# A change to a kernel

A Trainium2 kernel in raw Bass. Each change is traced through the code before it is run; then its result is given, and at the end why.

## The inputs

From the reference program:

~~~python
D_MODEL = 1024
BATCH = 1
SEQ = 512
DEPTH = 1
HEAD_DIM = 64
ROPE_THETA = 10000.0
RMS_EPS = 1e-6
NEG_INF = -1e30
BLOCK = 128
A_Q_HEADS = 8
A_KV_HEADS = 2
A_GROUP = A_Q_HEADS // A_KV_HEADS
WINDOW = 128
A_Q_WIDTH = A_Q_HEADS * HEAD_DIM
A_KV_WIDTH = A_KV_HEADS * HEAD_DIM
HY_WIDTH = D_MODEL // 2
HY_ORDER = 2
HY_DIRS = 2
HY_SHORT = 3
HY_BANDS = 16
HY_POS_DIM = 1 + 2 * HY_BANDS
HY_FILTER_HIDDEN = 64
HY_DECAY_TARGET = 1e-2
HY_FAST_PCT = 0.3
HY_SLOW_PCT = 1.5
C_HEADS = 4
C_WIDTH = C_HEADS * 2 * HEAD_DIM
N_BRANCH = 3
IN_SIZES = (A_Q_WIDTH, A_KV_WIDTH, A_KV_WIDTH, (HY_ORDER + 1) * HY_WIDTH, C_WIDTH, C_WIDTH, C_WIDTH, N_BRANCH * D_MODEL)
IN_COLS = sum(IN_SIZES)
IN_SPLITS = tuple(sum(IN_SIZES[:i + 1]) for i in range(len(IN_SIZES) - 1))
D_FF = -(-8 * D_MODEL // (3 * 256)) * 256
N_HEADS = D_MODEL // HEAD_DIM
N_FOX_HEADS = N_HEADS // 2
N_SB_HEADS = N_HEADS - N_FOX_HEADS
FOX_WIDTH = N_FOX_HEADS * HEAD_DIM
SB_WIDTH = N_SB_HEADS * HEAD_DIM
def setup_inputs(seed=0):
    out = dict(first_inputs(seed))
    for name, value in second_inputs(seed + 1).items():
        if name != "x":
            out[name + "_2"] = value
    return out
def setup_inputs(seed=0):
    import zlib
    import numpy as np
    out = dict(_drawn_inputs(seed))
    spreads = {}
    factors = {'sink_a': 8.0,
     'qn_a': 8.0,
     'kn_a': 8.0,
     'lam_q2': 2.769,
     'conv_b_2': 5.77,
     'subln_c': 3.019,
     'conv_b': 2.951,
     'filt_f1': 2.914,
     'filt_f2': 3.016,
     'fox_out_g_2': 3.291,
     'sb_out_g_2': 3.264,
     'ffn_norm_g_2': 2.796}
    for name, (base, spread) in spreads.items():
        noise = np.random.default_rng([zlib.crc32(name.encode()), seed]).standard_normal(out[name].shape)
        drawn = base * np.exp(spread * noise) if base else spread * noise
        out[name] = jnp.asarray(drawn.astype(out[name].dtype))
    for name, factor in factors.items():
        out[name] = (out[name] * factor).astype(out[name].dtype)
    return out
~~~

## The kernel

This version passes the check below. Parts that the changes do not touch are left out, as marked.

~~~python
import math
import numpy as np
import concourse.bass as bass
from concourse import mybir
F32 = mybir.dt.float32
F32R = mybir.dt.float32r
ALU = mybir.AluOpType
ACT = mybir.ActivationFunctionType
AX = mybir.AxisListType
S = 512
D = 1024
NEG = -1e30
EPS = 1e-6
LAM0 = 0.2
RAW, HL, LA = 3, 3, 2
def vec_layout():
    names = [
        ("g1", 8), ("g2", 8), ("g3", 8), ("g4", 8), ("cw", 36), ("cb", 12), ("hd", 8), ("gfox", 4), ("gsb", 4),
        ("cw2", 132), ("cb2", 44), ("subln", 1), ("sink", 8), ("fb", 1), ("b1", 1), ("f1", 1), ("b2", 1), ("f2", 1),
        ("qna", 64), ("kna", 64), ("qnc", 64), ("knc", 64), ("lq1", 64), ("lk1", 64), ("lq2", 64), ("lk2", 64),
        ("ident", 128), ("one", 1), ("half", 1), ("mhalf", 8), ("cos", 256), ("sin", 256),
        ("w1", 64), ("w2", 64),
# ... lines 23 to 28 left out
def groups():
    out = []
    for i in range(3):
        out.append(("hy%d" % i, 8, 512, "feat"))
    out += [("gB0", 8, 512, "feat"), ("gB1", 8, 512, "feat"), ("qa", 8, 512, "tok"), ("kva", 8, 256, "tok"),
            ("bB0", 4, 512, "feat"), ("bB1", 4, 512, "feat"), ("qc", 8, 512, "tok"), ("kc", 8, 512, "tok"),
# ... lines 35 to 37 left out
    for i in range(11):
        out.append(("up%d" % i, 8, 512, "feat"))
    out += [("dn0", 22, 512, "tok"), ("dn1", 22, 512, "tok")]
    out += [("sq", 8, 512, "feat"), ("sk", 8, 512, "feat"), ("fl", 8, 128, "feat"), ("sv", 8, 512, "tok"),
            ("fq", 8, 512, "feat"), ("fk", 8, 512, "feat"), ("fv", 8, 512, "tok"),
            ("xo0", 8, 512, "tok"), ("xo1", 8, 512, "tok")]
    for i in range(11):
        out.append(("vp%d" % i, 8, 512, "feat"))
    out += [("vd0", 22, 512, "tok"), ("vd1", 22, 512, "tok")]
    return out
def slot_table():
    table, offs, o = {}, [], 0
    for name, nk, n, mode in groups():
        first = len(offs)
        for _ in range(nk // 2):
            offs.append((o, 2 * n))
            o += 128 * 2 * n
        table[name] = (first, nk // 2, n, mode)
    return table, offs, o
class Item:
    def __init__(self, eng, fn, after, sem=None):
        self.eng, self.fn, self.after, self.sem = eng, fn, after, sem
        self.used, self.value = False, 0
def flat(xs):
    for x in xs:
        if x is None:
            continue
        if isinstance(x, (list, tuple)):
            yield from flat(x)
        else:
            yield x
class Queues:
    IN_ORDER = ("vector", "scalar", "gpsimd")
    ENGINES = ("tensor", "vector", "scalar", "gpsimd", "sync")
    def __init__(self, nc):
        self.nc = nc
        self.q = {e: [] for e in self.ENGINES}
        self.sem = {e: nc.alloc_semaphore("done_" + e) for e in self.ENGINES[:4]}
        self.dma_count = {}
    def put(self, eng, fn, after):
        it = Item(eng, fn, list(flat(after)))
        if eng in self.IN_ORDER and self.q[eng]:
            it.after.append(self.q[eng][-1])
        for a in it.after:
            a.used = True
        self.q[eng].append(it)
        return it
    def dma(self, eng, out, in_, sem, after):
        it = Item(eng, lambda e: e.dma_start(out, in_), list(flat(after)), sem)
        for a in it.after:
            a.used = True
        n = self.dma_count.get(id(sem), 0) + 16
        self.dma_count[id(sem)] = n
        it.value = n
        self.q[eng].append(it)
        return it
    def last(self, *engs):
        return [self.q[e][-1] for e in engs if self.q[e]]
    def number(self):
        for e in self.ENGINES[:4]:
            n = 0
            for it in self.q[e]:
                if it.sem is None and it.used:
                    n += 1
                    it.value = n
    def run(self, name, eng):
        seen = {}
        for it in self.q[name]:
# ... lines 106 to 110 left out
            for k, (v, sem) in need.items():
                if seen.get(k, 0) < v:
                    eng.wait_ge(sem, v)
                    seen[k] = v
            ins = it.fn(eng)
            if it.sem is not None:
                ins.then_inc(it.sem, 16)
            elif it.used:
                ins.then_inc(self.sem[name], 1)
def build(nc, d, out):
    B0 = 16512
    VEC, NV = vec_layout()
    TABLE, OFFS, _ = slot_table()
    def sb(name, kb, shape, dt=F32):
        return nc.alloc_sbuf_tensor_at(name, shape, dt, offset=B0 + int(kb * 1024))
    AR = 75
# ... lines 127 to 132 left out
    ps = [nc.alloc_psum_tensor(f"ps{i}", [128, 512], F32) for i in range(8)]
    bank_free = [[] for _ in range(8)]
    Q = Queues(nc)
    def V(fn, *after):
        return Q.put("vector", fn, after)
    def A(fn, *after):
        return Q.put("scalar", fn, after)
    def G(fn, *after):
        return Q.put("gpsimd", fn, after)
    def P(fn, *after):
        return Q.put("tensor", fn, after)
    def sem(name):
        return nc.alloc_semaphore(name)
    def load(out_, in_, s, *after, eng="sync"):
        return Q.dma(eng, out_, in_, s, after)
    def col(name, i=0, n=1, p=128):
        o, _ = VEC[name]
        return vec[0:p, o + i:o + i + n]
# ... lines 151 to 154 left out
    dma_tok, hi_tok, lo_tok, pe_tok = {}, {}, {}, {}
    n_slots = len(OFFS)
    state = {"dma": 0, "split": 0}
    def raw_view(i):
        o, w = OFFS[i]
        return d["ws"][o:o + 128 * w].rearrange("(p c) -> p c", p=128), w
    def issue_dma(upto):
        while state["dma"] < min(upto, n_slots):
            i = state["dma"]
            src, w = raw_view(i)
            dma_tok[i] = load(wraw[i % RAW][:, 0:w], src, s_raw[i % RAW],
                              lo_tok[i - RAW] if i >= RAW else None)
            state["dma"] += 1
# ... lines 168 to 184 left out
    background, deferred = [], []
    def later(n, fn):
        deferred.append([n, fn])
    def flush():
        for x in sorted(deferred, key=lambda x: x[0]):
            x[1]()
        deferred.clear()
    def tick():
        for x in deferred:
            x[0] -= 1
        due = [x for x in deferred if x[0] <= 0]
        deferred[:] = [x for x in deferred if x[0] > 0]
        for x in due:
            x[1]()
    def pump(n=1):
        for _ in range(n):
            if background:
                try:
                    next(background[0])
                except StopIteration:
                    background.pop(0)
    def drain():
        while background:
            pump()
# ... lines 209 to 249 left out
    def mm(o, l, r, st, sp, *after):
        return P(lambda e: e.matmul(o, l, r, start=st, stop=sp), *after)
    def tr(o, i, *after, n=128):
        return P(lambda e: e.transpose(o, i, ident[0:n, 0:n] if n < 128 else ident), t_vec, *after)
    def split_out(hi, lo, src, scale, *after):
        a = A(lambda e: e.activation(hi, src, ACT.Copy, scale=scale), *after)
        v = V(lambda e: e.scalar_tensor_tensor(lo, src, scale, hi.bitcast(F32), ALU.mult, ALU.subtract), a)
        return v
    small = sb("small", 68 + (NV * 4 + 31) // 32 * 32 / 1024, [128, 64])
    assert NV * 4 + 64 * 4 <= 7 * 1024, NV
    h_ready = {}
    def hT(k):
        return hThi[:, k, :], hTlo[:, k, :]
    def half_square(x, i, half, junk, *after):
        return A(lambda e: e.activation(junk, x[:, i, half * 512:half * 512 + 512], ACT.Square,
                                        accum_out=small[:, 48 + 2 * i + half:49 + 2 * i + half]), *after)
    def row_rstd(i, halves):
        c = 48 + 2 * i
        g = G(lambda e: e.tensor_scalar(small[:, i:i + 1], small[:, c:c + 1], 1.0 / D, EPS, ALU.mult, ALU.add),
              halves[0], t_vec)
        g = G(lambda e: e.tensor_scalar(small[:, 4 + i:5 + i], small[:, c + 1:c + 2], 1.0 / D, small[:, i:i + 1],
                                        ALU.mult, ALU.add), halves[1], g)
        return G(lambda e: e.tensor_tensor(small[:, 8 + i:9 + i], small[:, 4 + i:5 + i], col("mhalf"), ALU.pow), g)
    def scaled_rows(x, xs, xs_free):
        toks = []
        def row(i, halves):
            r = row_rstd(i, halves)
            toks.append(V(lambda e: e.tensor_scalar(xs[:, i, :], x[:, i, :], small[:, 8 + i:9 + i], None, ALU.mult),
                          r, xs_free()))
        return row, toks
    def norm(xs, g, toks, h_free):
        for k in range(8):
            b = (4 + k) % 8
            for i in range(4):
                t = tr(ps[b][:, i * 128:(i + 1) * 128], xs[:, i, k * 128:(k + 1) * 128], toks[i], bank_free[b])
            v = split_out(hThi[:, k, :], hTlo[:, k, :], ps[b][:], col(g, k), t, h_free)
            bank_free[b] = [v]
            h_ready[k] = v
        turn[0] = 1
        return v
# ... lines 290 to 321 left out
    TWO_PI = 2 * math.pi
    MAGIC = 1.5 * 2 ** 23
    C1 = 6.28125
    C2 = TWO_PI - C1
    def sine(dst, src, b, f, t):
        t = V(lambda e: e.tensor_scalar(ma[0][:], src, col(b, p=64), col(f, p=64), ALU.add, ALU.mult), t)
        u = V(lambda e: e.tensor_scalar(ma[1][:], ma[0][:], 1 / TWO_PI, MAGIC, ALU.mult, ALU.add), t)
        u = V(lambda e: e.tensor_scalar(ma[2][:], ma[1][:], MAGIC, None, ALU.subtract), u)
        u = V(lambda e: e.scalar_tensor_tensor(ma[3][:], ma[2][:], -C1, ma[0][:], ALU.mult, ALU.add), u)
        u = V(lambda e: e.scalar_tensor_tensor(ma[1][:], ma[2][:], -C2, ma[3][:], ALU.mult, ALU.add), u)
        u = V(lambda e: e.tensor_scalar(ma[3][:], ma[1][:], 3.1415925, -3.1415925, ALU.min, ALU.max), u)
        return t, A(lambda e: e.activation(dst, ma[3][:], ACT.Sin), u)
# ... lines 334 to 344 left out
    def filters():
# ... lines 346 to 355 left out
        for o in range(2):
            f, b = w3v[:, 2 * o, :], w3v[:, 2 * o + 1, :]
            v = V(lambda e, b=b, f=f: e.tensor_tensor(ma[0][:], f, b, ALU.add), t_f, t_h2)
            v = V(lambda e, b=b, f=f: e.tensor_tensor(b, f, b, ALU.subtract), v)
            t_ws.append(V(lambda e, f=f: e.tensor_copy(f, ma[0][:]), v))
        ma_done.extend(Q.last("vector", "scalar", "tensor"))
        yield
        v1 = V(lambda e: e.tensor_tensor_reduce(et[0][:, 0:64], col("lq1", 0, 64), col("lk1", 0, 64), 1.0, 0.0, ALU.mult,
# ... lines 364 to 367 left out
        v = V(lambda e: e.tensor_tensor(small[:, 41:42], small[:, 39:40], small[:, 38:39], ALU.subtract), a)
        t_lam.append(V(lambda e: e.tensor_scalar(lam, small[:, 41:42], LAM0, None, ALU.subtract), v))
        yield
        sq_free = [None] * 4
        acc_free = None
        for o in range(2):
            td, acc_tok = [], acc_free
            for tt in range(4):
                now = []
                for j, dst in enumerate((fs, fd)):
# ... lines 378 to 382 left out
                    bank_free[b] = [v]
                    td.append(v)
                    i = 2 * (tt % 2) + j
                    a = A(lambda e, i=i, dst=dst, tt=tt: e.activation(sq[i][:], dst[:, tt, :], ACT.Square), v, x_done,
                          sq_free[i])
                    if tt == 0 and j == 1:
                        a = A(lambda e, i=i: e.activation(sq[i][0:1, :], sq[i - 1][0:1, :], ACT.Copy))
                    now.append(a)
                    if tt == 0 and j == 0:
                        continue
# ... lines 393 to 432 left out
    U = sb("U", AR + 64, [128, 4, 512])
    W = sb("W", AR + 72, [128, 4, 512])
# ... lines 435 to 442 left out
    def hyena():
        f_done.extend(Q.last("tensor", "vector", "scalar", "gpsimd"))
        t_inv = load(inv[0][:], d["ip"], s_inv, f_done)
        t_inv = load(inv[1][:], d["im"], s_inv, f_done)
        src, src_tok = vT, [u_tok[0, b] for b in range(4)]
        sd_free, tok_free, y_free = f_done, f_done, f_done
        sdt = [None] * 4
        def both(c, src, *after):
            lo_, hi_ = src[:, c, 0:256], src[:, c, 256:512][:, ::-1]
            g = G(lambda e: e.tensor_tensor(sd[:, c, 0:256], lo_, hi_, ALU.add), *after)
            v = V(lambda e: e.tensor_tensor(sd[:, c, 256:512], lo_, hi_, ALU.subtract), *after)
            sdt[c] = [g, v]
        for o in range(2):
            tk = []
            if o == 0:
                for c in range(4):
                    both(c, src, src_tok[c], sd_free)
            yield
            for tt in range(4):
# ... lines 462 to 465 left out
                bank_free[b] = [a]
                tk.append(a)
            sd_free = Q.last("tensor")
            yield
            yt = []
            for ft in range(4):
# ... lines 472 to 477 left out
                t0, t1 = tm[2 * (ft % 2)], tm[2 * (ft % 2) + 1]
                tm_free = yt[-2] if len(yt) >= 2 else y_free
                V(lambda e, bp=bp, cre=cre, ft=ft: e.tensor_tensor(U[:, ft, :], ps[bp][:], cre, ALU.mult), t, y_free)
                v1 = V(lambda e, bm=bm, cim=cim, t0=t0: e.tensor_tensor(t0[:], ps[bm][:], cim, ALU.mult), tm_free)
# ... lines 482 to 486 left out
                bank_free[bm] = [v3]
                yt.append(g)
                yield
            tok_free = Q.last("tensor")
            nt = []
            for c in range(4):
# ... lines 493 to 497 left out
                a = A(lambda e, c=c, o=o, src=src, z=z: e.activation(z[:], src[:, c, :], ACT.Copy,
                                                                     scale=col("hd", 4 * o + c)), Q.last("vector"))
                for ap, parts in ((s_, ((U, 0, 0), (U, 0, 1), (W, 1, 2), (W, 1, 3))),
                                  (d_, ((W, 1, 0), (W, 1, 1), (U, 0, 2), (U, 0, 3)))):
# ... lines 502 to 509 left out
                v = V(lambda e, c=c, g=g, z=z: e.tensor_tensor(g[:, c, :], g[:, c, :], z[:], ALU.mult), v,
                      u_tok[1 + o, c])
                nt.append(v)
                if o == 0:
                    both(c, g, v, sd_free)
                else:
                    a = A(lambda e, c=c: e.activation(obhi[:, c, :], x2T[:, c, :], ACT.Copy), v, y0_done)
# ... lines 517 to 527 left out
    for gidx in range(3):
        def evac(b, p, t, gidx=gidx):
            assert ma_done
            f = gidx * 4 + b
            dst = uT[gidx][:, b, :]
            a = A(lambda e: e.activation(dst, p[:], ACT.Identity, bias=col("cb", f), scale=col("cw", 12 + f)),
                  t, ma_done)
            v = V(lambda e: e.scalar_tensor_tensor(dst[:, 1:S], p[:, 0:S - 1], col("cw", f), dst[:, 1:S],
                                                   ALU.mult, ALU.add), a)
            v = V(lambda e: e.scalar_tensor_tensor(dst[:, 0:S - 1], p[:, 1:S], col("cw", 24 + f),
                                                   dst[:, 0:S - 1], ALU.mult, ALU.add), v)
            u_tok[gidx, b] = v
            return [v]
# ... lines 541 to 543 left out
    def gate_group(name, rate=1):
        i = gate_n[0] % 2
        gate_n[0] += 1
        def evac(b, p, t):
            a = A(lambda e: e.activation(gate[i][:, b, :], p[:], ACT.Tanh, scale=0.5), t, gate_free[i], x_done)
            gate_tok[i, b] = a
            return [a]
        gemm(name, hT, hready, evac, rate=rate)
        return i
# ... lines 553 to 561 left out
    def rope_tables():
        for gi, nm in enumerate(("qna", "kna", "qnc", "knc")):
            o, _ = VEC[nm]
            g0 = vec[:, o:o + 64].unsqueeze(1).to_broadcast([128, 4, 64])
            glo = vec[:, o:o + 32].unsqueeze(1).to_broadcast([128, 4, 32])
            ghi = vec[:, o + 32:o + 64].unsqueeze(1).to_broadcast([128, 4, 32])
            V(lambda e, gi=gi, g0=g0: e.tensor_tensor(rt[:, 2 * gi, :, :], cosv, g0, ALU.mult), hy_done, t_vec)
            V(lambda e, gi=gi, ghi=ghi: e.tensor_tensor(rt[:, 2 * gi + 1, :, 0:32], sinv[:, :, 0:32], ghi, ALU.mult))
            V(lambda e, gi=gi, glo=glo: e.tensor_tensor(rt[:, 2 * gi + 1, :, 32:64], sinv[:, :, 32:64], glo, ALU.mult))
            yield
    background.append(rope_tables())
    nsink = small[:, 24:32]
    t_nsink = V(lambda e: e.tensor_scalar(nsink, col("sink", 0, 8), -1.0, None, ALU.mult), hy_done)
# ... lines 575 to 578 left out
    PT = [sb(f"PT{i}", AR + (102.5, 104, 1.5)[i], [128, 384]) for i in range(3)]
# ... lines 580 to 595 left out
    def rope(b, p, t, H, ti, dst, toks, key):
        W = H * 64
# ... lines 598 to 613 left out
        tok = {}
        def scale():
            tok[0] = V(lambda e: e.tensor_tensor(hv(r), hv(r), rs_.unsqueeze(2).to_broadcast([128, H, 64]), ALU.mult),
                       g_rs)
            G(lambda e: e.tensor_tensor(o1, r2_, sa, ALU.mult), tok[0], tq_free[b % 2])
            tok[1] = G(lambda e: e.tensor_tensor(o2, r1, sb_, ALU.mult))
        def times_cos():
            tok[2] = V(lambda e: e.tensor_tensor(hv(q0), hv(r), cg, ALU.mult), tok[0], tp_free[b % 2])
        def add():
            tok[3] = V(lambda e: e.tensor_tensor(r, q0, q1, ALU.add), tok[2], tok[1])
            tp_free[b % 2] = tq_free[b % 2] = [tok[3]]
        def across():
            for j in range(nj):
                t = tr(ps[4 + b % 2][:, j * 128:(j + 1) * 128], r[:, j * 128:(j + 1) * 128], tok[3], bank_free[4 + b % 2])
            raw_free[b] = [t]
            a = A(lambda e: e.activation(dst[:, :, b * 128:(b + 1) * 128],
                                         ps[4 + b % 2][:, 0:W].rearrange("p (j t) -> p j t", j=nj), ACT.Copy), t, hy_done)
            bank_free[4 + b % 2] = [a]
            toks[key, b] = a
        steps.append((scale, times_cos, add))
        later(3 + b // 2, across)
        if b % 2:
            two = tuple(steps)
            steps.clear()
            def products():
                for i in range(2):
                    for step in two:
                        step[i]()
            def sums():
                for step in two:
                    step[2]()
            later(1 + b // 2, products)
            later(2 + b // 2, sums)
        return [done]
    ra = {}
    def evac_kva(b, p, t):
        a2 = A(lambda e: e.activation(va[:, b, :], p[:, 128:256], ACT.Copy), t, hy_done)
        return rope(b, p, t, 2, 1, kaT, ra, "k") + [a2]
# ... lines 652 to 654 left out
    def att_a():
        units = [(n, h) for n in range(4) for h in range(8)]
        info = {}
        while len(ra) < 8 or not b_done:
            yield
        ra_all = list(ra.values())
        def s1(u):
# ... lines 662 to 664 left out
            W = 128 * (k1 - k0 + 1)
# ... lines 666 to 668 left out
            T = T8[u % 4]
# ... lines 670 to 673 left out
            bank_free[b] = [v]
            a1 = A(lambda e: e.activation(T[:, 0:W], T[:, 0:W], ACT.Exp, bias=st[:, c:c + 1], scale=-1.0,
                                          accum_out=st[:, c + 2:c + 3]), v)
            a2 = A(lambda e: e.activation(st[:, c + 3:c + 4], col("sink", h), ACT.Exp, bias=st[:, c:c + 1]))
            info[u] = dict(k0=k0, W=W, T=T, c=c, tok=[a1, a2])
        def s1b(u):
            i = info[u]
            c, T, W = i["c"], i["T"], i["W"]
            v = V(lambda e: e.tensor_tensor(st[:, c + 4:c + 5], st[:, c + 2:c + 3], st[:, c + 3:c + 4], ALU.add),
                  i["tok"])
            v = V(lambda e: e.reciprocal(st[:, c + 5:c + 6], st[:, c + 4:c + 5]), v)
            i["tok"] = V(lambda e: e.tensor_scalar(T[:, 0:W], T[:, 0:W], st[:, c + 5:c + 6], None, ALU.mult), v)
        def s2(u):
            i = info[u]
            for k in range(i["W"] // 128):
                t = tr(ps[6][:, k * 128:(k + 1) * 128], i["T"][:, k * 128:(k + 1) * 128], i["tok"], bank_free[6])
            i["pt"] = t
            W = i["W"]
            prev = info[u - 3]["pv"] if u >= 3 else b_done
            a = A(lambda e: e.activation(PT[u % 3][:, 0:W], ps[6][:, 0:W], ACT.Copy), t, prev, hy_done)
            bank_free[6] = [a]
            i["ev"] = a
        def s3(u):
            n, h = units[u]
            i = info[u]
            j, base, kv = h % 4, 64 * (h // 4), h // 4
            nk = i["W"] // 128
            for k in range(nk):
                t = mm(ps[7][base:base + 64, j * 128:(j + 1) * 128], va[:, i["k0"] + k, kv * 64:kv * 64 + 64],
                       PT[u % 3][:, k * 128:(k + 1) * 128], k == 0, k == nk - 1, i["ev"], bank_free[7])
            i["pv"] = t
            if h == 7:
                hi = oahi[:, :, n * 128:(n + 1) * 128]
                lo = oalo[:, :, n * 128:(n + 1) * 128]
                src = ps[7][:].rearrange("p (j t) -> p j t", j=4)
                a = A(lambda e: e.activation(hi, src, ACT.Copy), t, hy_done)
                v = V(lambda e: e.tensor_tensor(lo, src, hi.bitcast(F32), ALU.subtract), a)
                bank_free[7] = [v]
                info["oa", n] = v
        for u in range(len(units) + 4):
            if 3 <= u < len(units) + 3:
                s2(u - 3)
            if u < len(units):
                s1(u)
            if 1 <= u <= len(units):
                s1b(u - 1)
            if u >= 4:
                s3(u - 4)
            yield
        oa_tok.extend(info["oa", n] for n in range(4))
    oa_tok = []
    def branch_group(name, gi, act, ready, half, first, rate=1):
        def evac(b, p, t):
            m = merged[:, 4 * half + b, :]
            gt = gate[gi][:, b, :]
            if first:
                v = V(lambda e: e.scalar_tensor_tensor(m, gt, 1.0, p[:], ALU.add, ALU.mult), t, gate_tok[gi, b],
                      hy_done)
                mtok[half, b] = v
                return [v]
            v = V(lambda e: e.scalar_tensor_tensor(gt, gt, 1.0, p[:], ALU.add, ALU.mult), t, gate_tok[gi, b])
            mtok[half, b] = G(lambda e: e.tensor_tensor(m, m, gt, ALU.add), v, mtok[half, b])
            return [v]
        gemm(name, act, ready, evac, rate=rate)
        gate_free[gi] = Q.last("vector", "gpsimd")
    background.append(att_a())
    for half in range(2):
        branch_group("bB%d" % half, half, lambda k: (obhi[:, k, :], oblo[:, k, :]), lambda k, b: ob_tok[0], half, True, rate=2)
    b_done.extend(Q.last("tensor"))
    rc = {}
    def evac_vc(b, p, t):
        a = A(lambda e: e.activation(vc[:, b, :], p[:], ACT.Copy), t, hy_done, tq_free[1])
        rc["v", b] = a
        return [a]
# ... lines 748 to 763 left out
    def att_c():
        units = [(n, h) for n in range(4) for h in range(4)]
        info = {}
        def s1(u):
# ... lines 768 to 772 left out
            for c in range(2):
# ... lines 774 to 780 left out
                a = A(lambda e, b=b, oo=oo, c=c: e.activation(P2[c][:], ps[b][:], ACT.Exp, bias=st[:, oo + 1:oo + 2],
                                                              scale=0.125, accum_out=st[:, oo + 2:oo + 3]), v, prev,
                      a_done)
                bank_free[b] = [a]
                la.append(a)
            info[u] = dict(P=P2, tok=la, o=o)
        def s1b(u):
            i = info[u]
            o, P2, h = i["o"], i["P"], units[u][1]
            v = V(lambda e: e.reciprocal(st[:, o + 3:o + 4], st[:, o + 10:o + 11]), i["tok"])
            v = V(lambda e: e.scalar_tensor_tensor(st[:, o + 4:o + 5], st[:, o + 3:o + 4], lam, st[:, o + 2:o + 3],
                                                   ALU.mult, ALU.mult), v, t_lam)
            V(lambda e: e.reciprocal(st[:, 16 + 4 * (units[u][0] % 2) + h:17 + 4 * (units[u][0] % 2) + h], st[:, o + 2:o + 3]))
            i["tok"] = V(lambda e: e.scalar_tensor_tensor(P2[0][:], P2[1][:], st[:, o + 4:o + 5], P2[0][:], ALU.mult,
                                                          ALU.add), v)
            i["rtok"] = i["tok"]
            i["P"] = P2[0]
        def s2(u):
            i = info[u]
            for k in range(4):
                t = tr(ps[6][:, k * 128:(k + 1) * 128], i["P"][:, k * 128:(k + 1) * 128], i["tok"], bank_free[6])
            i["pt"] = t
            a = A(lambda e: e.activation(PTc[u % 3][:], ps[6][:], ACT.Copy), t,
                  info[u - 3]["pv"] if u >= 3 else None, a_done)
            bank_free[6] = [a]
            i["ev"] = a
        def s3(u):
            n, h = units[u]
            i = info[u]
            for k in range(4):
                t = mm(ps[7][:, h * 128:(h + 1) * 128], PTc[u % 3][:, k * 128:(k + 1) * 128],
                       vc[:, k, h * 128:(h + 1) * 128], k == 0, k == 3, i["ev"], bank_free[7])
            i["pv"] = t
            if h == 3:
                hv = lambda ap: ap.rearrange("p (h d) -> p h d", h=4)
                r0 = st[:, 16 + 4 * (n % 2):20 + 4 * (n % 2)].unsqueeze(2).to_broadcast([128, 4, 128])
                v = V(lambda e: e.tensor_tensor(hv(ocs[:]), hv(ps[7][:]), r0, ALU.mult), t, i["rtok"], a_done,
                      Q.last("tensor"))
                bank_free[7] = [v]
                a = A(lambda e: e.activation(oc[:], ocs[:], ACT.Square), v, a_done)
                info["raw"] = (n, a)
        def s3b():
            n, a = info.pop("raw")
            hv = lambda ap: ap.rearrange("p (h d) -> p h d", h=4)
            v = V(lambda e: e.tensor_reduce(st[:, 100:104], hv(oc[:]), AX.X, ALU.add), a)
            g = G(lambda e: e.tensor_scalar(st[:, 104:108], st[:, 100:104], 1.0 / 128, EPS, ALU.mult, ALU.add), v)
            g = G(lambda e: e.tensor_tensor(st[:, 108:112], st[:, 104:108], col("mhalf", 0, 4), ALU.pow), g)
            g = G(lambda e: e.tensor_scalar(st[:, 112:116], st[:, 108:112], 1.0 - LAM0, 0.0, ALU.mult, ALU.add), g)
            info["ocs"] = (n, G(lambda e: e.tensor_tensor(hv(ocs[:]), hv(ocs[:]),
                                                          st[:, 112:116].unsqueeze(2).to_broadcast([128, 4, 128]),
                                                          ALU.mult), g))
        def s4():
            n, v = info.pop("ocs")
            for k in range(4):
                t = tr(ps[6][:, k * 128:(k + 1) * 128], ocs[:, k * 128:(k + 1) * 128], v, bank_free[6])
            src = ps[6][:].rearrange("p (j t) -> p j t", j=4)
            hi, lo = ochi[:, :, n * 128:(n + 1) * 128], oclo[:, :, n * 128:(n + 1) * 128]
            a = A(lambda e: e.activation(hi, src, ACT.Copy, scale=col("subln")), t, a_done)
            oc_tok[n] = V(lambda e: e.scalar_tensor_tensor(lo, src, col("subln"), hi.bitcast(F32), ALU.mult,
                                                           ALU.subtract), a)
            bank_free[6] = [oc_tok[n]]
        for u in range(len(units) + 6):
            if 2 <= u < len(units) + 2:
                s2(u - 2)
            if u < len(units):
                s1(u)
            if 1 <= u <= len(units):
                s1b(u - 1)
            if "ocs" in info:
                s4()
            if "raw" in info:
                s3b()
            if 3 <= u < len(units) + 3:
                s3(u - 3)
            yield
    background.append(att_c())
    for half in range(2):
        branch_group("bA%d" % half, half, lambda k: (oahi[:, k, :], oalo[:, k, :]), lambda k, b: oa_tok, half, False, rate=2)
# ... lines 859 to 866 left out
    for half in range(2):
        def evac(b, p, t, half=half):
# ... lines 869 to 876 left out
            def split():
                a = A(lambda e: e.activation(hThi[:, k, :], m, ACT.Copy, scale=0.5), g, h_free1)
                m_ready[k] = V(lambda e: e.scalar_tensor_tensor(hTlo[:, k, :], m, 0.5, hThi[:, k, :].bitcast(F32),
                                                                ALU.mult, ALU.subtract), a)
            later(1, split)
            return [v]
        gemm("bC%d" % half, lambda k: (ochi[:, k, :], oclo[:, k, :]), lambda k, b: oct, evac)
    xs = sb("xs", AR + 16, [128, 4, D])
    junk = sb("junk", AR + 130, [128, 512])
    def residual(names, act, ready, row, junk_free=None):
        toks = {}
        for half in range(2):
            def evac(b, p, t, half=half):
                xa = x[:, b, half * 512:half * 512 + 512]
                v = V(lambda e: e.tensor_tensor(xa, p[:], xa, ALU.add), t, tx2)
                if half and b:
                    row(b - 1, [toks[0, b - 1], toks[1, b - 1]])
                toks[half, b] = half_square(x, b, half, junk[:], v, junk_free)
                return [v]
            gemm(names % half, act, ready, evac, banks=1)
        row(3, [toks[0, 3], toks[1, 3]])
# ... lines 898 to 903 left out
    def ffn(tag, conv):
        a_free = Q.last("tensor", "vector", "scalar", "gpsimd")
        ready = {}
        for j in range(11):
            pend = {}
            def evac(b, p, t, j=j):
                f = 2 * j + b % 2
                i = 4 * (j % 2) + b
                if conv:
                    c = f + 22 * (b // 2)
                    dst = ft[i]
                    a = A(lambda e: e.activation(dst[:], p[:], ACT.Identity, bias=col("cb2", c),
                                                 scale=col("cw2", 88 + c)), t, a_free, ft_free[i])
                    v = V(lambda e: e.scalar_tensor_tensor(dst[:, 1:S], p[:, 0:S - 1], col("cw2", 44 + c),
                                                           dst[:, 1:S], ALU.mult, ALU.add), a)
# ... lines 919 to 921 left out
                    if b < 2:
                        pend[b] = v
                        return free
                    g = ft[i - 2]
                    def tail(v=v, g=g, dst=dst, f=f, i=i, u=pend[b - 2]):
                        a = A(lambda e: e.activation(g[:], g[:], ACT.Silu), u)
                        w = V(lambda e: e.tensor_tensor(g[:], g[:], dst[:], ALU.mult), v, a)
                        a = A(lambda e: e.activation(achi[:, f, :], g[:], ACT.Copy), w, a_free)
                        ready[f] = V(lambda e: e.tensor_tensor(aclo[:, f, :], g[:], achi[:, f, :].bitcast(F32),
                                                               ALU.subtract), a)
                        ft_free[i] = [ready[f]]
                        ft_free[i - 2] = [ready[f]]
                    later(b - 1, tail)
                    return free
                else:
                    if b < 2:
                        pend[b] = A(lambda e: e.activation(ft[i][:], p[:], ACT.Silu), t, a_free, ft_free[i])
                        free = [pend[b]]
                    else:
                        g = ft[i - 2]
                        v = V(lambda e: e.tensor_tensor(g[:], g[:], p[:], ALU.mult), t, pend[b - 2])
                        free = [v]
                if b >= 2:
# ... lines 945 to 972 left out
    s_mk = sem("s_mk")
    t_mk = load(mk[:], d["mask2"], s_mk, b2)
    r2 = {}
    def copy_evac(dst, key, scale):
        def evac(b, p, t):
            a = A(lambda e: e.activation(dst[:, b, :], p[:], ACT.Copy, scale=scale), t, b2)
            r2[key, b] = a
            return [a]
        return evac
    gemm("sq", hT, hready, copy_evac(sqT, "sq", 0.125))
    gemm("sk", hT, hready, copy_evac(skT, "sk", 1.0))
    fw = [W5[i] for i in range(4)]
    s_F = sem("s_F")
    fF = {}
    def evac_fl(b, p, t):
        z, e_, m_, s_ = (w[0:8, :] for w in fw)
        v = V(lambda e: e.tensor_scalar(z, p[0:8, :], col("fb", p=8), None, ALU.add), t, b2)
        a = A(lambda e: e.activation(e_, z, ACT.Abs), v)
        a = A(lambda e: e.activation(e_, e_, ACT.Exp, scale=-1.0), a)
        a = A(lambda e: e.activation(e_, e_, ACT.Ln, bias=col("one", p=8)), a)
        v2 = V(lambda e: e.tensor_scalar(m_, z, 0.0, None, ALU.min), v)
        v3 = V(lambda e: e.tensor_tensor_scan(s_, m_, e_, 0.0, ALU.add, ALU.subtract), v2, a)
        v4 = V(lambda e: e.tensor_scalar(z, s_, 8.0, None, ALU.mult), v3)
        v5 = V(lambda e: e.tensor_scalar(m_, s_, -8.0, None, ALU.mult), v3)
        m1 = G(lambda e: e.memset(Qf[64:66, :, :], 1.0), b2)
        m2 = G(lambda e: e.memset(Kf[64:66, :, :], 1.0))
        fF[0] = load(Qf[65:66, :, :], z, s_F, v4, m1)
        fF[1] = load(Kf[64:65, :, :], m_, s_F, v5, m2)
        return [v]
    A(lambda e: e.preload_act_table_set("natural_log_exp_and_others"), b2)
    gemm("fl", hT, hready, evac_fl, banks=2)
    w5_free = [fF[0], fF[1]]
    o_tok = {}
    on_free = [None]
    def out_norm(n, j0, gname, key, bank, pend, *after):
        a = A(lambda e: e.activation(W5[4][:], W5[3][:], ACT.Square, accum_out=st2[:, 80:81]), *after)
        def scale():
            g = G(lambda e: e.tensor_scalar(st2[:, 81:82], st2[:, 80:81], 1.0 / 512, EPS, ALU.mult, ALU.add), a)
            g = G(lambda e: e.tensor_tensor(st2[:, 82:83], st2[:, 81:82], col("mhalf"), ALU.pow), g)
            g = G(lambda e: e.tensor_scalar(W5[5][:], W5[3][:], st2[:, 82:83], 0.0, ALU.mult, ALU.add), g, on_free[0])
            on_free.append(g)
        def across():
            g = on_free.pop()
            for k in range(4):
                t = tr(ps[bank][:, k * 128:(k + 1) * 128], W5[5][:, k * 128:(k + 1) * 128], g, bank_free[bank])
            on_free[0] = t
            for k in range(4):
                hi = ohi[:, j0 + k, n * 128:(n + 1) * 128]
                p = ps[bank][:, k * 128:(k + 1) * 128]
                a = A(lambda e, hi=hi, p=p, k=k: e.activation(hi, p, ACT.Copy, scale=col(gname, k)), t, o_free[key])
            for k in range(4):
                hi = ohi[:, j0 + k, n * 128:(n + 1) * 128]
                lo = olo[:, j0 + k, n * 128:(n + 1) * 128]
                p = ps[bank][:, k * 128:(k + 1) * 128]
                w = V(lambda e, hi=hi, lo=lo, p=p, k=k: e.scalar_tensor_tensor(lo, p, col(gname, k), hi.bitcast(F32),
                                                                              ALU.mult, ALU.subtract), a)
            o_tok[key, n] = w
            bank_free[bank] = [w]
        pend.extend([scale, nothing, across])
    Lb = [sb(f"Lb{i}", AR + 32 + 2 * i if i < 4 else AR + 54, [128, 512]) for i in range(5)]
    zb = [sb(f"zb{i}", AR + 48 + 2 * i, [128, 512]) for i in range(3)]
    nb_ = W5[0:3]
    o_free = {"s": b2}
    left = []
    pairs = [(n, h) for two in ((3, 0), (2, 1)) for h in range(8) for n in two]
    nothing = lambda: None
    def att_s():
        units = pairs
        info = {}
        pend = []
        def s1(u):
            n, h = units[u]
            b, base, j = 4, 64 * (h % 2), h // 2
            W = 128 * (n + 1)
            nr, L, z = nb_[u % 3], Lb[u % 5], zb[u % 3]
            mm(ps[b][:, 0:W], sqT[base:base + 64, j, n * 128:(n + 1) * 128], skT[base:base + 64, j, 0:W],
               True, False, rs, bank_free[b])
            t = mm(ps[b][:, n * 128:W], ident, mk[:, 512:640], False, True, t_mk)
            a = A(lambda e: e.activation(z[:, 0:W], ps[b][:, 0:W], ACT.Copy), t, info[u - 3]["sum"] if u >= 3 else b2)
            bank_free[b] = [a]
            v1 = V(lambda e: e.scalar_tensor_tensor(L[:, 0:W], z[:, 0:W], -1.0, z[:, 0:W], ALU.mult, ALU.max), a,
                   info[u - 5]["pt"] if u >= 5 else b2)
            v2 = V(lambda e: e.tensor_scalar(nr[:, 0:W], z[:, 0:W], -1.0, 0.0, ALU.mult, ALU.min), w5_free)
            info[u] = dict(nr=nr, L=L, z=z, W=W, abs=v1, neg=v2)
        def s1b(u):
            i = info[u]
            L, W = i["L"], i["W"]
            a = A(lambda e: e.activation(L[:, 0:W], L[:, 0:W], ACT.Exp, scale=-1.0), i["abs"])
            i["ln"] = A(lambda e: e.activation(L[:, 0:W], L[:, 0:W], ACT.Ln, bias=col("one")), a)
        def s1c(u):
            i = info[u]
            nr, L, z, W = i["nr"], i["L"], i["z"], i["W"]
            v = V(lambda e: e.tensor_tensor_scan(nr[:, 0:W][:, ::-1], nr[:, 0:W][:, ::-1], L[:, 0:W][:, ::-1], 0.0,
                                                 ALU.add, ALU.subtract), i["neg"], i["ln"])
            i["sum"] = G(lambda e: e.tensor_tensor(L[:, 0:W], z[:, 0:W], nr[:, 0:W], ALU.add), v)
        def s1d(u):
            i = info[u]
            L, W = i["L"], i["W"]
            i["tok"] = A(lambda e: e.activation(L[:, 0:W], L[:, 0:W], ACT.Exp), i["sum"])
        def s2(u):
            i = info[u]
            W = i["W"]
            for k in range(W // 128):
                t = tr(ps[6][:, k * 128:(k + 1) * 128], i["L"][:, k * 128:(k + 1) * 128], i["tok"], bank_free[6])
            i["pt"] = t
            v = V(lambda e: e.tensor_copy(PT2[u % 2][:, 0:W], ps[6][:, 0:W]), t,
                  info[u - 2]["pv"] if u >= 2 else b2)
            bank_free[6] = [v]
            i["ev"] = v
        def s3(u):
            n, h = units[u]
            i = info[u]
            b = 5 if n > 1 else 7
            rv = [r2["sv", k] for k in range(n + 1)]
            for k in range(n + 1):
                t = mm(ps[b][:, h * 64:(h + 1) * 64], PT2[u % 2][:, k * 128:(k + 1) * 128],
                       sv[:, k, h * 64:(h + 1) * 64], k == 0, k == n, i["ev"], rv, bank_free[b])
            i["pv"] = t
            if h == 7:
                if left:
                    left.pop(0)()
                a = A(lambda e: e.activation(W5[3][:], ps[b][:], ACT.Copy), t, w5_free, Q.last("gpsimd"))
                bank_free[b] = [a]
                last_two = u >= 30
                out_norm(n, 0, "gsb", "s", 3 if last_two else 6, left if last_two else pend, a)
        N = len(units)
        for u in range(N + 5):
# ... lines 1100 to 1107 left out
            if 2 <= u < N + 2:
                s1d(u - 2)
            if pend:
                pend.pop(0)()
            if 5 <= u < N + 5:
                s3(u - 5)
            yield
    rs = [r2[k, b] for k in ("sq", "sk") for b in range(4)]
    background.append(att_s())
    gemm("sv", hT, hready, copy_evac(sv, "sv", 1.0))
    def head_evac(dst, key):
        def evac(b, p, t):
            if b % 2:
                V(lambda e: e.tensor_copy(dst[0:64, 2 * b, :], p[0:64, :]), t, b2)
                a = V(lambda e: e.tensor_copy(dst[0:64, 2 * b + 1, :], p[64:128, :]))
            else:
                A(lambda e: e.activation(dst[0:64, 2 * b, :], p[0:64, :], ACT.Copy), t, b2)
                a = A(lambda e: e.activation(dst[0:64, 2 * b + 1, :], p[64:128, :], ACT.Copy))
            r2[key, b] = a
            return [a]
        return evac
# ... lines 1129 to 1138 left out
    def att_f():
        units = pairs
        info = {}
        pend = [nothing, nothing] + left
        def s1(u):
            n, h = units[u]
            b = u % 3
            W = 128 * (n + 1)
            T = Tf[u % 6]
            t = mm(ps[b][:, 0:W], Qf[:, h, n * 128:(n + 1) * 128], Kf[:, h, 0:W], True, True, rf, bank_free[b])
            c = u % 6
            m0 = 128 * (3 - n)
            v = V(lambda e: e.tensor_tensor_reduce(T[:, 0:W], ps[b][:, 0:W], mk[:, m0:m0 + W], -0.125, 3e38, ALU.add,
                                                   ALU.min, st2[:, c:c + 1]), t, t_mk,
                  info[u - 6]["pt"] if u >= 6 else s_done)
            bank_free[b] = [v]
            sm = st2[:, 48 + 8 * n + h:49 + 8 * n + h]
            a = A(lambda e: e.activation(T[:, 0:W], T[:, 0:W], ACT.Exp, bias=st2[:, c:c + 1], scale=-1.0, accum_out=sm), v)
            info[u] = dict(T=T, tok=a, W=W)
        def s2(u):
            i = info[u]
            W = i["W"]
            b = 4 + u % 2
            for k in range(W // 128):
                t = tr(ps[b][:, k * 128:(k + 1) * 128], i["T"][:, k * 128:(k + 1) * 128], i["tok"], bank_free[b])
            i["pt"] = t
            pv = info[u - 4]["pv"] if u >= 4 else s_done
            if u % 2:
                i["ev"] = A(lambda e: e.activation(PTf[u % 4][:, 0:W], ps[b][:, 0:W], ACT.Copy), t, pv)
            else:
                i["ev"] = V(lambda e: e.tensor_copy(PTf[u % 4][:, 0:W], ps[b][:, 0:W]), t, pv)
            bank_free[b] = [i["ev"]]
        def s3(u):
            n, h = units[u]
            i = info[u]
            b = 6 if n > 1 else 7
            for k in range(n + 1):
                t = mm(ps[b][:, h * 64:(h + 1) * 64], PTf[u % 4][:, k * 128:(k + 1) * 128],
                       fv[:, k, h * 64:(h + 1) * 64], k == 0, k == n, i["ev"], rfv, bank_free[b])
            i["pv"] = t
            if h == 7:
                c = 48 + 8 * n
                v = V(lambda e: e.reciprocal(st2[:, 40:48], st2[:, c:c + 8]), i["tok"])
                v = V(lambda e: e.tensor_tensor(W5[3][:].rearrange("p (h d) -> p h d", h=8),
                                                ps[b][:].rearrange("p (h d) -> p h d", h=8),
                                                st2[:, 40:48].unsqueeze(2).to_broadcast([128, 8, 64]), ALU.mult),
                      v, t, Q.last("gpsimd"))
                bank_free[b] = [v]
                out_norm(n, 4, "gfox", "f", 3, pend, v)
        N = len(units)
        for u in range(N + 6):
            if u < N:
                s1(u)
            if 3 <= u < N + 3:
                s2(u - 3)
            if pend:
                pend.pop(0)()
            if 5 <= u < N + 5:
                s3(u - 5)
            yield
        for i, fn in enumerate(pend):
            later(1 if i < len(pend) - 1 else 2, fn)
    background.append(att_f())
    drain()
    row, row_toks = scaled_rows(x, xs, lambda: Q.last("tensor", "vector", "scalar", "gpsimd"))
    residual("xo%d", lambda k: (ohi[:, k, :], olo[:, k, :]), lambda k, b: o_tok["s" if k < 4 else "f", b], row)
    norm(xs, "g4", row_toks, Q.last("tensor"))
    act, ready = ffn("vp", True)
    fg = sb("fg", AR + 104, [128, D])
    s_fg = sem("s_fg")
    t_fg = load(fg[:], d["fg"], s_fg, Q.last("tensor", "vector", "scalar", "gpsimd"))
    s_out = sem("s_out")
    o_dram = out.rearrange("b (i p) c -> p (b i) c", p=128)
    outs = []
    def out_row(i, halves):
        g = row_rstd(i, halves)
        for h in range(2):
            c = slice(512 * h, 512 * h + 512)
            v = V(lambda e, c=c: e.scalar_tensor_tensor(xs[:, i, c], x[:, i, c], small[:, 8 + i:9 + i], fg[:, c],
                                                        ALU.mult, ALU.mult), g, t_fg,
                  Q.last("tensor", "vector", "scalar", "gpsimd"))
            outs.append(load(o_dram[:, i, c], xs[:, i, c], s_out, v))
    residual("vd%d", act, ready, out_row)
    t_out = outs[-1]
    t_out.used = True
    assert state["split"] == n_slots
    Q.number()
    with nc.Block() as block:
        @block.sync
        def _(e):
            Q.run("sync", e)
            e.wait_ge(s_out, 16 * len(outs))
        @block.tensor
        def _(e):
            Q.run("tensor", e)
        @block.vector
        def _(e):
            Q.run("vector", e)
        @block.scalar
        def _(e):
            Q.run("scalar", e)
        @block.gpsimd
        def _(e):
            Q.run("gpsimd", e)
def _tables():
    f = np.float32
    t = {}
    pos = np.arange(S, dtype=f)
    inv = f(10000.0) ** (-np.arange(0, 64, 2, dtype=f) / f(64))
    ang = pos[:, None] * inv[None, :]
    c, s = np.cos(ang).astype(f), np.sin(ang).astype(f)
    tile = lambda a: np.ascontiguousarray(a.reshape(4, 128, -1).transpose(1, 0, 2))
# ... lines 1251 to 1274 left out
def _layout(inp):
# ... lines 1276 to 1278 left out
    VEC, NV = vec_layout()
    vec = np.zeros((128, NV), f)
    def put(name, a, p=128):
        o, w = VEC[name]
        vec[0:p, o:o + w] = a
# ... lines 1284 to 1307 left out
    put("mhalf", -0.5)
    put("cos", tb.pop("cos"))
    put("sin", tb.pop("sin"))
    put("w1", g["filt_w1"][0], 33)
    put("w2", g["filt_w2"][0], 64)
    TABLE, OFFS, total = slot_table()
    ws = np.empty(total, f)
    def pack(name, w):
        first, n_s, n, _ = TABLE[name]
        a = w.reshape(n_s, 2, 128, n).transpose(0, 2, 1, 3)
        o = OFFS[first][0]
        ws[o:o + a.size] = np.ascontiguousarray(a).reshape(-1)
# ... lines 1320 to 1354 left out
def kernel(**inputs):
    import concourse.bacc as bacc
    from concourse.bass_utils import run_bass_kernel_spmd
    nc = bacc.Bacc("TRN2", target_bir_lowering=False, num_devices=1)
    arrays = _layout(inputs)
    d = {k: nc.dram_tensor("in_" + k, a.shape, F32, kind="ExternalInput").ap() for k, a in arrays.items()}
    out = nc.dram_tensor("out", (1, S, D), F32, kind="ExternalOutput").ap()
    build(nc, d, out)
    r = run_bass_kernel_spmd(nc, [{"in_" + k: a for k, a in arrays.items()}], core_ids=[0])
    return r.results[0]["out"]
~~~

## The check

Each version is built for the chip and then run in the instruction-level simulator with its race detector on. The run must end, and the outputs must be finite and agree with the reference within bounds. A version can fail by a data race, a semaphore race, a deadlock, NaN or inf, wrong values, a read of memory that it has not written, or a refusal by the build. The simulator fills memory that was never written with NaN and refuses most reads of bytes that still belong to an earlier tile. The race detector takes semaphore waits and drains, with what follows from them, as order. Queue order serves between TensorE's matmuls and transposes, except in the row-tile case below; on another engine it does not order a compute instruction's write after an earlier compute instruction's read, whatever the distance. It also counts as data races, when nothing orders them, two engines on one PSUM bank and 32-partition quadrant, reads included; two matmuls from different row tiles of one tiling mode into one bank and quadrant; and two Pool instructions in which different Q7 cores both read or both write the same 16 partitions, the cores being counted from each operand's start partition. A wait on an engine's compute instruction covers its earlier compute instructions. Most reads of SBUF or PSUM bytes last written under another tensor's name are refused, padding included.

## Change 1, to the kernel above

~~~diff
--- before.py
+++ after.py
@@ -1020,6 +1020,9 @@
                 hi = ohi[:, j0 + k, n * 128:(n + 1) * 128]
                 p = ps[bank][:, k * 128:(k + 1) * 128]
                 a = A(lambda e, hi=hi, p=p, k=k: e.activation(hi, p, ACT.Copy, scale=col(gname, k)), t, o_free[key])
+            on_free.append(a)
+        def rest():
+            a = on_free.pop()
             for k in range(4):
                 hi = ohi[:, j0 + k, n * 128:(n + 1) * 128]
                 lo = olo[:, j0 + k, n * 128:(n + 1) * 128]
@@ -1028,7 +1031,10 @@
                                                                               ALU.mult, ALU.subtract), a)
             o_tok[key, n] = w
             bank_free[bank] = [w]
-        pend.extend([scale, nothing, across])
+        def both():
+            across()
+            rest()
+        pend.extend([scale, nothing, both] if bank == 6 else [scale, nothing, across, rest])
     Lb = [sb(f"Lb{i}", AR + 32 + 2 * i if i < 4 else AR + 54, [128, 512]) for i in range(5)]
     zb = [sb(f"zb{i}", AR + 48 + 2 * i, [128, 512]) for i in range(3)]
     nb_ = W5[0:3]
@@ -1197,7 +1203,7 @@
                 s3(u - 5)
             yield
         for i, fn in enumerate(pend):
-            later(1 if i < len(pend) - 1 else 2, fn)
+            later(1 if i < len(pend) - 2 else 2, fn)
     background.append(att_f())
     drain()
     row, row_toks = scaled_rows(x, xs, lambda: Q.last("tensor", "vector", "scalar", "gpsimd"))
~~~

### Trace

1. The diff, hunk by hunk.
- Hunk 1 ends `across` after the ScalarE `hi` copies, appends token `a` to `on_free`, and opens `rest`, which pops it. It touches `ps[bank]`, `ohi`, `olo`, `o_tok` and `bank_free[bank]`.
- Hunk 2 adds `both`. Bank 6 queues three steps and bank 3 queues four.
- Hunk 3 changes the delays given to steps still in `pend` when `att_f` ends.

2. Bank 6 callers. `att_s` with `last_two` false runs `both`, which issues the same instructions in the same order; the push and pop of `on_free` cancel.

3. Bank 3 callers. `pairs` has 32 units, and h == 7 falls on u = 14 (n=3), 15 (n=0), 30 (n=2) and 31 (n=1). Bank 3 serves `att_s` u = 30 and 31 through `left`, and all four `att_f` calls.

4. `left` by hand, with S for scale, N for nothing, A for across and R for rest.
- s3(30): `left` is empty and becomes [S30, N, A30, R30].
- s3(31): `left.pop(0)()` runs S30, then `left` becomes [N, A30, R30, S31, N, A31, R31].
- `att_f` prefixes two `nothing` steps, giving nine entries that pop on trips 0 to 8. The order is A30 (3), R30 (4), S31 (5), A31 (7), R31 (8).
- Lines 1129 to 1138 are left out, and nothing is assumed about them.

5. Does `on_free` hand out the wrong token here? The list starts as [t].
- S30 gives [t, g30].
- A30 pops g30, sets entry 0 to its transposes and pushes a30.
- R30 pops a30.
- S31 waits on `on_free[0]`, the A30 transposes, before it rewrites `W5[5]`.
- A31 waits on `bank_free[3]`, which R30 set three trips earlier.

Each pop receives its own token.

6. `att_f`, middle pair. In the loop, `pend.pop(0)()` precedes `s3(u - 5)`.
- Trip 19: s3(14) queues [S14, N, A14, R14].
- Trip 20: S14 runs, then s3(15) rewrites `W5[3]` behind `Q.last("gpsimd")`, which is S14's last instruction, and queues four more steps.
- Trips 21 to 27 run N, A14, R14, S15, N, A15, R15, so the order of step 5 repeats.
- S15 reads `st2[:, 80:81]` and `W5[3]` on trip 24, and the next writer comes on trip 35.
- `att_f` uses banks 0 to 2, 4, 5, 6 and 7 elsewhere, so nothing else enters bank 3 between A and R.

7. `att_f`, last pair. The loop covers trips 0 to 37.
- Trip 35: s3(30) queues four steps.
- Trip 36: S30 runs and s3(31) queues four more.
- Trip 37: N pops, leaving [A30, R30, S31, N, A31, R31], of length 6.
- With `i < 4`, the first four get delay 1, while A31 and R31 get delay 2.
- `tick` runs due entries in list order, so A31 precedes R31.
- The original left [A30, S31, N, A31], with only A31 at delay 2. Every `o_tok` entry therefore appears on the same tick as before: ("f",2) on tick 1 and ("f",1) on tick 2. The lookup `o_tok["f", b]` meets no new gap.

8. Does `xo0` write bank 3 while the deferred steps use it? `gemm` is left out, including what `banks=1` selects and where it ticks. The printed lines show A and R of one unit falling in a single `tick` call, so no matmul is traced between them. S31 and N add only GpSimd work before A31. The bank-3 instruction order equals the original: transposes, ScalarE copies, VectorE `lo`, then `bank_free[3] = [w]`. No new window opens.

9. Does a gap between A and R exist while some `gemm` runs? The gaps fall on trips 3–4, 7–8, 22–23 and 26–27 of `att_f`. `background.append(att_f())` is followed directly by `drain()`, which only pumps generators, so no `gemm` interleaves.

10. ScalarE against VectorE on bank 3. The Trainium skill, "PSUM — Partial Sum Buffer", states that two engines on one bank and quadrant collide, reads included. R waits on `a`, the last ScalarE copy, which covers the earlier three and, through `t`, the transposes. The next transposes wait on `w`, which follows `a`. The VectorE read of `hi` closes on the same wait.

11. Write hazards on `olo`. `lo` is ordered after `o_free[key]` through `a`. `put` chains each VectorE and ScalarE item to its predecessor, and the counted values are those which `number` assigns after tracing. Every wait names an item traced earlier, so no cycle forms.

12. Delayed readers of `W5[3]` and `st2[80:83]` from `att_s` u = 31. S31 moves from trip 4 to trip 5. The first overwrite is s3(14) on trip 19, behind `Q.last("gpsimd")`. Outside `out_norm`, `att_f` writes `st2` columns 0–5, 40–47 and 48–79, which are disjoint from 80–82.

13. Weighing. No token mix-up, missing `o_tok` entry, bank conflict or cycle was found. The riskiest new access is the postponed VectorE read of `ps[3]` in `rest`. It is closed by `a = on_free.pop()` as its wait, and by `bank_free[bank] = [w]` being set before the next `across`. The remaining uncertainty lies in the left-out lines 1129 to 1138 and in `gemm`. The forecast is that the version passes.

Verdict before the run: it passes the check (chance of passing: 88 in 100).

### Result

The version passed the check.

## Why change 1 passed

A near version failed with a data race:

~~~text
PsumBankConflict: PSUM bank conflict (core 0): Activation READ(ps6) and the earlier PE WRITE(ps6) both use PSUM bank 6, partitions 0-31, and nothing orders them: the earlier instruction is PE instruction #4729 and engine Activation is only synchronized with PE instructions through #4719.
Prior Instruction I-5980 :  PE Matmult out=[dt.float32@ps6_set+128:[[512, 128], [1, 128]]] in=[dt.float32@vec_60_set+798:[[1576, 128], [1, 128]], dt.float32@Lb4_184_set+128:[[512, 128], [1, 128]]] start_tensor_calc=True stop_tensor_calc=True is_transpose=True tile_size=(128, 128) tile_position=(0, 0)  update:S[done_tensor]++1
[cut]
~~~

From that version to this one:

~~~diff
--- before.py
+++ after.py
@@ -1032,5 +1032,8 @@
             o_tok[key, n] = w
             bank_free[bank] = [w]
-        pend.extend([scale, nothing, across, rest])
+        def both():
+            across()
+            rest()
+        pend.extend([scale, nothing, both] if bank == 6 else [scale, nothing, across, rest])
     Lb = [sb(f"Lb{i}", AR + 32 + 2 * i if i < 4 else AR + 54, [128, 512]) for i in range(5)]
     zb = [sb(f"zb{i}", AR + 48 + 2 * i, [128, 512]) for i in range(3)]
~~~

The split leaves a gap: `across` fills `ps[bank]`, but `bank_free[bank] = [w]` is set only in `rest`. Any writer traced between the two waits on a stale token.

Bank 6 has such a writer: `s2` of `att_s` transposes `i["L"]` into `ps[6]` behind `bank_free[6]`. The line `[scale, nothing, both] if bank == 6` runs both halves in one pop, so the next `s2` waits on `w`, which follows `a` and the ScalarE copies.

The near version queued `across, rest` for bank 6 too. Its message shows PE #4729 (I-5980) transposing `Lb4` into `ps6`, while the Activation reader is synchronized only through #4719. The offset `+128` with a `done_tensor` update marks the last transpose of a unit with W = 256. That is likely u = 19 (n = 1, 19 % 5 = 4), racing the `hi` copies for u = 14; the trip of `s2` is left out.

The deciding rule, from the message and the Trainium skill, "PSUM — Partial Sum Buffer", is that two engines on one bank and quadrant need an order.

Bank 3 tolerates the gap in the printed code: `att_f` writes it only through `across`, which always follows the previous `rest`, and `drain()` runs no `gemm`. With `len(pend) - 2`, the last `across` and `rest` share one delay. A chip run of either version: not run.

The trace in hindsight. The forecast was right. Steps 2, 6, 7 and 9 decided it: bank 6 keeps its order through `both`, and nothing enters bank 3 in the gaps on trips 3–4, 7–8, 22–23 and 26–27.

Step 2 closed bank 6 by equivalence and did not name `s2` as the writer that makes `both` necessary. Step 13 ranked the `ps[3]` read as riskiest, while the near version failed on bank 6.

Step 8 rested on the left-out `gemm`, and steps 4 and 12 on the left-out lines before `att_f`. The pass settles both doubts for the simulator only.

To carry over. When a deferred step that fills and drains a PSUM bank is split so that the bank's free token is updated in the later half, list every writer of that bank traced in the gap, caller by caller. Each of them waits on the old token.
